# A change to a kernel

A Trainium2 kernel in raw Bass. Each change is traced through the code before it is run; then its result is given, and at the end why.

## The inputs

From the reference program:

~~~python
D_MODEL = 1024
BATCH = 1
SEQ = 512
DEPTH = 1
DEC_BATCH = 8
DEC_SEQ = 1
PAST_LEN = 1024
PAGE_SIZE = 128
HEAD_DIM = 64
POOL_WINDOWS = (2, 4, 8, 16)
POOL_WIDTH = D_MODEL // 4
POOL_GROUP = POOL_WIDTH // len(POOL_WINDOWS)
POOL_STATE = max(POOL_WINDOWS) - 1
NSA_WIDTH = D_MODEL // 2
NSA_HEADS = NSA_WIDTH // HEAD_DIM
NSA_KV_HEADS = 2
NSA_REP = NSA_HEADS // NSA_KV_HEADS
N_BRANCH = 3
CMP_BLOCK = 32
CMP_STRIDE = 16
CMP_HIDDEN = 2 * HEAD_DIM
SEL_BLOCK = 64
SEL_TOPK = 16
CMP_PER_SEL = SEL_BLOCK // CMP_STRIDE
WINDOW = 512
FORCE_BONUS = 1000.0
MEM_LEN = 256
MEM_WIDTH = D_MODEL - POOL_WIDTH - NSA_WIDTH
MEM_HEADS = 4
MEM_HEAD_DIM = MEM_WIDTH // MEM_HEADS
ROPE_DIM = HEAD_DIM // 4
ROPE_THETA = 500000.0
N_EXPERT_GROUPS = 4
EXPERTS_PER_GROUP = 8
TOP_K_INNER = 2
EXPERT_FF = 512
Q_BLOCK = 128
N_KV_SLOTS = 4
NSA_KV_WIDTH = N_BRANCH * 2 * NSA_KV_HEADS * HEAD_DIM
GATE_WIDTH = NSA_HEADS * N_BRANCH
EPS = 1e-6
~~~

The reference program's inputs, by name, type and shape:

~~~text
x_prompt: float32 [1, 512, 1024]
x_sample: float32 [8, 1, 1024]
cache_kv: float32 [1, 80, 128, 4, 2, 64]
cache_win: float32 [1, 8, 512, 2, 2, 64]
state_pool: float32 [1, 8, 15, 256]
cache_mem_kv: float32 [1, 8, 256, 2, 4, 64]
page_table: int32 [8, 8]
mem_prompt: float32 [1, 256, 1024]
g_attn: float32 [1, 1024]
w_in: float32 [1, 1024, 1816]
g_q: float32 [1, 64]
g_k: float32 [1, 3, 64]
pe_cmp: float32 [1, 2, 32, 64]
w_cmp1: float32 [1, 2, 2048, 128]
w_cmp2: float32 [1, 2, 128, 64]
w_pool: float32 [1, 4, 64, 64]
s_pool: float32 [1, 256]
g_mem: float32 [1, 1024]
w_mem_kv: float32 [1, 1024, 512]
g_mq: float32 [1, 64]
g_mk: float32 [1, 64]
g_mix: float32 [1, 1024]
w_out: float32 [1, 1024, 1024]
g_ffn: float32 [1, 1024]
w_router1: float32 [1, 1024, 4]
b_router1: float32 [1, 4]
w_router2: float32 [1, 1024, 4, 8]
b_router2: float32 [1, 4, 8]
w_gate: float32 [1, 4, 8, 1024, 512]
w_up: float32 [1, 4, 8, 1024, 512]
w_down: float32 [1, 4, 8, 512, 1024]
~~~

## The kernel

This version passes the check below. Parts that the changes do not touch are left out, as marked.

~~~python
from contextlib import ExitStack
import concourse.bass as bass
from concourse import mybir
F32 = mybir.dt.float32
BF16 = mybir.dt.bfloat16
I32 = mybir.dt.int32
U32 = mybir.dt.uint32
ALU = mybir.AluOpType
ACT = mybir.ActivationFunctionType
AX = mybir.AxisListType
P = 128
D = 1024
KD = D // P
T = 512
NB = 8
PAST = 1024
PAGE = 128
HD = 64
R, G = 4, 2
H = R * G
MEM = 256
# ... lines 22 to 29 left out
NC_P = T // 16 - 1
NC_S = PAST // 16 - 1
NSEQ = NB + 1
N_ITEMS = 2 + TILES + 1
ORDER = [0, 1, NB] + list(range(2, NB))
HALVES = [(s, hf) for s in ORDER for hf in range(2 if s < NB else 1)]
KP = ORDER.index(NB)
U0, Q0, K0, M0, V0, G0 = 0, 256, 768, 1152, 1408, 1792
ZW = 1816
ZC = ZW // 4
# ... lines 40 to 43 left out
KF = FF // P
# ... lines 45 to 49 left out
UNIT = KD * FF
HALF = UNIT // 2
RING = 11
PARTS = 4 * KD * CAP + 2 * FF + D
C_ID = 0
C_CAUS = C_ID + P
C_CADD = C_CAUS + P
C_CMUL = C_CADD + TILES * 32
# ... lines 58 to 60 left out
C_ONE = C_UP + P
C_RG = C_ONE + P
C_S8 = C_RG + 64
# ... lines 64 to 75 left out
TURN = [3, 2, 1, 0]
# ... lines 77 to 83 left out
def constants():
# ... lines 85 to 100 left out
    for w, win in enumerate(WINDOWS):
# ... lines 102 to 104 left out
        before = ((tout + P - tin < win) & (tout + P - tin > 0)) / np.float32(win)
        first = ((tin <= tout) & (tout - tin < win)) / np.minimum(tout + 1, win).astype(np.float32) - eye
# ... lines 107 to 138 left out
    def then(self, ins):
        self.n += 1
        ins.then_inc(self.sem, 1)
        self.eng.wait_ge(self.sem, self.n)
class Kernel:
    def __init__(self, nc, ins, outs):
        self.nc, self.ins, self.outs = nc, ins, outs
# ... lines 146 to 161 left out
    def c(self, at, n, rows=P):
        return self.consts[0:rows, at:at + n]
# ... lines 164 to 169 left out
    def project(self):
        nc, I, O = self.nc, self.ins, self.outs
        st = ExitStack()
        first, sample = 2, 3
# ... lines 174 to 178 left out
        early = self.w_b[:, 0:6 * ZW].rearrange("p (k n) -> p k n", n=ZW)
        late, xT, junk, g_head, stat, scratch, xbuf = self.front_parts(
            (2 * ZW, 2 * KD * P, 2 * (V0 - Q0), V0 - Q0 + HD * MH, n_items * 4, D, 3 * D))
        late = late.rearrange("p (k n) -> p k n", n=ZW)
# ... lines 183 to 194 left out
        S = lambda n: self.sem(n, st)
# ... lines 196 to 219 left out
        def in_psum(t, a):
            if t < first:
                return pz[:, t, :]
            return self.ps[32 * a:32 * a + NB, 6 + a // 2, 0:ZC] if t == sample else pz[:, a, 0:ZC]
        def sync(sp):
# ... lines 225 to 227 left out
            sp.dma_start(self.consts[:, C_ID:C_ID + P], I["consts"][:, C_ID:C_ID + P]).then_inc(ident_in, 16)
# ... lines 229 to 231 left out
            for j in range(4):
                sp.dma_start(early[:, 2 * j:2 * j + 2, :] if j < 3 else late[:, :, :], I["w_in"].rearrange("(p k) n -> p k n", k=KD)[:, 2 * j:2 * j + 2, :]).then_inc(win_in[j], 16)
# ... lines 234 to 257 left out
            for n in range(first, n_items):
# ... lines 259 to 265 left out
                dst = kv[at:at + r, :].rearrange("p (b s c) -> p b s c", b=2, s=2)
                sp.dma_start(dst[:, :, 0, :], k3(t, r)[:, 0:2, :]).then_inc(kv_stored, 16)
                sp.wait_ge(z_ready, done(n + 1))
                sp.dma_start(dst[:, :, 1, :], v3(t, r)[:, 0:2, :]).then_inc(kv_stored, 16)
# ... lines 270 to 272 left out
                else:
                    dst = O["win_s"].rearrange("(b n) c -> b n c", b=NB)[:, T - 1, :]
                    sp.dma_start(dst[:, 0:128], k3(t, r)[:, 2, :]).then_inc(stored, 16)
                    sp.dma_start(dst[:, 128:256], v3(t, r)[:, 2, :]).then_inc(stored, 16)
# ... lines 277 to 279 left out
        def gpsimd(pool):
            pool.wait_ge(win_in[3], 16)
            src = I["cache_win"].rearrange("(b n) c -> b (n c)", b=NB)
            dst = O["win_s"].rearrange("(b n) c -> b (n c)", b=NB)
            w = (T - 1) * 256
            pool.dma_start(dst[:, 0:w].rearrange("b (a n) -> b a n", a=7), src[:, 256:256 + w].rearrange("b (a n) -> b a n", a=7)).then_inc(self.moved, 16)
            src = I["state_pool"].rearrange("(b n) c -> b (n c)", b=NB)
            dst = O["pool_s"].rearrange("(b n) c -> b (n c)", b=NB)
            pool.dma_start(dst[:, 0:(STATE - 1) * 256], src[:, 256:STATE * 256]).then_inc(self.moved, 16)
        def vector(dve):
# ... lines 290 to 298 left out
            def take_x(t):
# ... lines 300 to 305 left out
                nc.vector.tensor_tensor(turned_rows(t)[:, :, 0:r], pt[:, :, 0:r], g_cols[:, 1 if t < first else 0, :].unsqueeze(2).broadcast_to([P, KD, r]),
                                        ALU.mult).then_inc(xT_ready, 1)
            def heads(t, lo, hi, part):
# ... lines 309 to 315 left out
                dve.wait_ge(sq_ready, part + 1)
                ch.then(nc.vector.tensor_reduce(gs, junk[0:r, t % 2, lo * HD:hi * HD].rearrange("p (n d) -> p n d", d=HD), AX.X, ALU.add))
                nc.vector.tensor_scalar(gs, gs, 1.0 / HD, EPS, ALU.mult, ALU.add).then_inc(gms_ready, 1)
                dve.wait_ge(grms_ready, part + 1)
                ch.then(nc.vector.reciprocal(gs, gs))
                ch.then(nc.vector.tensor_tensor(b3, b3, gs.unsqueeze(2).broadcast_to([r, n, HD]), ALU.mult))
                last = nc.vector.tensor_tensor(buf, buf, g_head[0:r, V0 - Q0:V0 - Q0 + w] if t < first else g_head[0:r, lo * HD:hi * HD], ALU.mult)
                if t < first or lo > 0:
# ... lines 324 to 330 left out
                if t == first:
# ... lines 332 to 350 left out
        def scalar(act):
# ... lines 352 to 355 left out
            def keep(t, a):
                act.wait_ge(z_in_psum, done(t) + a + 1)
                dst = memz[:, t, :] if t < first else zt(t)[0:rows[t], a * ZC:(a + 1) * ZC]
                if t != sample:
                    nc.scalar.activation(dst, in_psum(t, a), ACT.Copy, scale=stat[0:rows[t], t, 3:4]).then_inc(z_ready, 1)
                else:
                    nc.scalar.copy(dst, in_psum(t, a)).then_inc(z_ready, 1)
            def squares(t, lo, hi, part):
# ... lines 364 to 367 left out
            def roots(t, lo, hi, part):
                act.wait_ge(gms_ready, part + 1)
# ... lines 370 to 400 left out
        def tensor(pe):
            def turn(t):
# ... lines 403 to 409 left out
                for k in range(KD):
                    ins = nc.tensor.transpose(pt[:, k, 0:r], x[0:r, k:D:KD], self.c(C_ID, r, r))
                ins.then_inc(xT_in_psum, 1)
            def bank_free(t, a):
                if t == first and a < 2:
                    pe.wait_ge(z_ready, a + 1)
                if t > sample:
                    pe.wait_ge(z_ready, done(first if t == sample + 1 else t - 1) + a + 1)
            def product(t, a, k):
                r = rows[t]
                rhs = w_in[k][:, a * ZC:(a + 1) * ZC] if t >= first else w_mem[:, k, :]
# ... lines 421 to 425 left out
            for t in range(n_items):
                if first < t < n_items - 1:
                    turn(t + 1)
                pe.wait_ge(xT_ready, t + 1)
                if t < first:
# ... lines 431 to 436 left out
                elif t == first or t == sample:
                    for a in range(4):
                        bank_free(t, a)
                    for k in range(KD):
                        if t == first and k % 2 == 0:
# ... lines 442 to 444 left out
                        if t == first and k == 5:
# ... lines 446 to 453 left out
    def load_half(self, sp, i):
        s, hf = HALVES[i]
        dst = self.raw[:, i % 4, :, :, :]
        if s == NB:
            for c in range(2):
                sp.dma_start(dst[:, c, :, 0:256], self.outs["kv_p"][256 * c:256 * c + 256, 0:256].rearrange("(p t) c -> p t c", t=2)).then_inc(self.kv_in[i % 4], 16)
            return
        src = self.ins["cache_kv"].rearrange("(g p t) c -> g p (t c)", p=64, t=2)
        for pg in range(4):
            at = sp.value_load(self.pages[0:1, bass.ds(s * NB + 4 * hf + pg, 1)], min_val=0, max_val=src.shape[0] - 1)
            half = slice(64 * (pg % 2), 64 * (pg % 2) + 64)
            sp.dma_start(dst[half, pg // 2, :, :].rearrange("p t c -> p (t c)"),
                         src[bass.ds(at, 1), :, :].rearrange("g p c -> (g p) c")).then_inc(self.kv_in[i % 4], 16)
# ... lines 467 to 473 left out
    def stream(self):
        nc, I, O = self.nc, self.ins, self.outs
        st = ExitStack()
        S = lambda n: self.sem(n, st)
        raw, w1 = self.raw, self.w1
        kvc = self.xg.rearrange("p u (c a t d) -> p u c a t d", c=2, a=4, t=2)
        NG3 = 3 * G * NC_S
        xk, KsT, KwT, KmT, gxk, _, xv, gxv, _, Q, Qm, w2, w2pad, imp, scb, sst, kTn, gat, g64, hbias, zb, _, winK, memK = self.front_parts(
            (3072, 1024, 512, 512, NG3, 182, 3072, NG3, 290, NB * 72, 2 * NB * 36, 128, 256, 96, 64, 16, 16, 24, 3, 2, 256, 35, 1024, 1024))
        XT = [a.rearrange("p (s g r m) -> p s g r m", s=3, g=G, r=8) for a in (xk, xv)]
        gx = [gxk, gxv]
        gt = self.os_buf[:, 0:2 * NG3].rearrange("p (q n) -> p q n", q=2)
        KmT = KmT.rearrange("p (a n) -> p a n", a=2)
        winK = self.winK = winK.rearrange("p (u j c) -> p u j c", u=2, j=4)
        memK = self.memK = memK.rearrange("p (u j c) -> p u j c", u=2, j=2)
        Qm = Qm.rearrange("p (a n) -> p a n", a=2)
        w2, w2pad, kTn = (a.rearrange("p (q n) -> p q n", q=2) for a in (w2, w2pad, kTn))
        scb, gat, g64 = scb[0:64, :], gat[0:NB, :], g64[0:64, :]
        sst = sst[0:64, :].rearrange("p (a b) -> p a b", a=4)
        imp = imp[0:64, :].rearrange("p (a b) -> p a b", a=6)
# ... lines 494 to 496 left out
        wk_in, mk_in = self.wk_in, self.mk_in = tuple([S(f"{n}_in{j}") for j in range(2)] for n in ("wk", "mk"))
        v_in, w_in_, zeroed, steps_d, vs_ready, xt_cleared, pe_ready = (S(n) for n in (
            "v_in", "cmp_w_in", "zeroed", "stream_dve", "vs_ready", "xt_cleared", "pe_ready"))
        small_in_psum, q_ready, turned, out_a, out_d, sorted_ = (S(n) for n in (
            "small_in_psum", "q_ready", "turned", "out_a", "out_d", "sorted"))
        hid_in_psum, hx_ready, he_ready, gel_ready, kc_in_psum, vc_in_psum, kc_ready, vc_ready = (S(n) for n in (
            "hid_in_psum", "hx_ready", "he_ready", "gel_ready", "kc_in_psum", "vc_in_psum", "kc_ready", "vc_ready"))
        gate_out, gate_in, gclamp, gexp, gsig = (S(n) for n in ("gate_out", "gate_in", "gclamp", "gexp", "gsig"))
# ... lines 505 to 512 stand in the diff
        first = {s: sum(units[r] for r in ORDER[:j]) for j, s in enumerate(ORDER)}
        NUNIT = sum(units.values())
# ... lines 515 to 520 stand in the diff
        def half_free(eng, i):
            eng.wait_ge(sorted_, i + 1)
            eng.wait_ge(vs_ready, sum(s < NB for s, _ in HALVES[:i + 1]))
            eng.wait_ge(turned, after_half(i))
        late = self.w_a[:, 2048:6144]
        Vm = [self.w_a[:, at:at + 2048].rearrange("p (b j d) -> p b j d", b=4, j=2) for at in (6144, 0)]
        ssb, swb, smb = late[0:64, 0:1040], late[0:64, 1040:1568], late[0:32, 2400:2656]
        pTw = late[:, 1568:1824].rearrange("p (a b) -> p a b", a=4)
        pTm = late[:, 1824:1888].rearrange("p (a b) -> p a b", a=2)
        pTs = late[:, 1888:2400].rearrange("p (a b) -> p a b", a=8)
        dgn = late[0:64, 2656:2784].rearrange("p (a b) -> p a b", a=2)
        nw = late[0:NB, 2784:2912].rearrange("p (a b) -> p a b", a=2)
# ... lines 533 to 550 stand in the diff
                if j == 0:
                    at = (2 * G) * NC_S + NC_P + 1
                    ch.then(nc.vector.tensor_copy(hbias[:, q:q + 1], ps[:, 6 + q, at:at + 1]))
                x, t = gx[q], gt[:, q, :]
                ch.then(nc.vector.tensor_scalar(x, ps[:, 6 + q, 0:NG3], hbias[:, q:q + 1], None, ALU.add))
                ch.then(nc.vector.tensor_tensor(t, x, x, ALU.mult))
                ch.then(nc.vector.tensor_scalar(t, t, 0.044715, 1.0, ALU.mult, ALU.add))
# ... lines 558 to 560 left out
            def keep_k(j):
                dve.wait_ge(kc_in_psum, j + 1)
                nc.vector.tensor_copy(kcT[:, 3 * j:3 * j + 3, 0:NC_S], ps[:, 6, 0:3 * NC_S].rearrange("p (s n) -> p s n", s=3)).then_inc(kc_ready, 1)
            def keep_v(j):
                dve.wait_ge(vc_in_psum, j + 1)
                nc.vector.tensor_copy(vc[0:NC_S, 3 * j:3 * j + 3, :], ps[0:NC_S, 7, 0:384].rearrange("p (s n) -> p s n", s=3)).then_inc(vc_ready, 1)
# ... lines 567 to 575 left out
            nc.vector.tensor_copy(kTn[:, :, :], cmp_[:, 48:64].rearrange("p (a b) -> p a b", a=2))
            for g in range(G):
                half = slice(64 * g, 64 * g + 64)
                nc.vector.tensor_copy(Q[half, :].rearrange("p (b x) -> p b x", x=72)[:, :, g:g + 2 * R:2],
                                      cmp_[half, 0:32].rearrange("p (r b) -> p b r", r=R))
                for hp in range(2):
                    h = 2 * hp + g
                    ins = nc.vector.tensor_copy(Qm[half, hp, :].rearrange("p (b x) -> p b x", x=36)[:, :, h:h + 1],
                                                cmp_[half, 32 + 8 * hp:40 + 8 * hp].unsqueeze(2))
# ... lines 585 to 588 left out
            def peak(j, rows, src, mark):
                ch.then(nc.vector.tensor_reduce(sst[0:rows, j, 0:1], src, AX.X, ALU.max))
                ch.then(nc.vector.tensor_scalar(sst[0:rows, j, 1:2], sst[0:rows, j, 0:1], -SCALE, None, ALU.mult))
                marks[mark] = ch.n
            def weights(j, rows, probs, gate, mark):
                ch.then(nc.vector.reciprocal(sst[0:rows, j, 3:4], sst[0:rows, j, 2:3]))
                if gate is None:
                    ch.then(nc.vector.tensor_scalar(probs, probs, sst[0:rows, j, 3:4], None, ALU.mult))
                else:
                    ch.then(nc.vector.tensor_scalar(probs, probs, sst[0:rows, j, 3:4], gate, ALU.mult, ALU.mult))
                if mark:
                    marks[mark] = ch.n
            for s in ORDER[1:3]:
                out(s)
            for j in range(2):
                a, b, c = ORDER[3 * j + 3:3 * j + 6]
                gelu(j, 0)
                out(a)
                gelu(j, 1)
                out(b)
                keep_k(j)
                keep_v(j)
# ... lines 611 to 624 stand in the diff
            weights(1, 32, smb[:, :], None, None)
# ... lines 626 to 631 stand in the diff
            ch.then(nc.vector.tensor_reduce(imp[:, 0, :], hid[0:64, 0:64].rearrange("p (n k) -> p n k", k=4), AX.X, ALU.add))
            ch.then(nc.vector.tensor_reduce(sst[:, 0, 0:1], imp[:, 0, 1:15], AX.X, ALU.min))
# ... lines 634 to 650 stand in the diff
            marks["sp"] = ch.n
            gelu(2, 1)
            keep_v(2)
            dve.wait_ge(o_in_psum, 4)
            nc.vector.tensor_copy(oa, win0[:, 0:256]).then_inc(oT_ready, 1)
            dve.wait_ge(os_in_psum, 1)
            nc.vector.tensor_copy(self.o_s[:, 0:512], ps[0:NB, 4, :])
# ... lines 658 to 675 left out
        def gpsimd(pool):
# ... lines 677 to 680 left out
            def take_vs(i):
                s, hf = HALVES[i]
                if s < NB:
                    nc.gpsimd.tensor_copy(Vs[:, s, 2 * hf:2 * hf + 2, :, :].rearrange("p c t d -> p (c t) d"),
# ... lines 685 to 693 left out
            nc.gpsimd.memset(Q, 0.0).then_inc(zeroed, 1)
            nc.gpsimd.memset(Qm[:, :, :], 0.0).then_inc(zeroed, 1)
            nc.gpsimd.memset(w2pad[:, :, :], 0.0).then_inc(zeroed, 1)
            nc.gpsimd.memset(scb[:, :], 0.0).then_inc(zeroed, 1)
            nc.gpsimd.memset(imp[:, :, :], 0.0).then_inc(zeroed, 1)
            def sort(i):
                s, hf = HALVES[i]
                self.half_in(pool, i)
                r, h = HALVES[i - 2]
                pool.wait_ge(turned, first[r] + 2 * h + 2)
# ... lines 704 to 721 left out
            with nc.allow_non_contiguous_dma("192 gates"):
                for b in range(NB):
                    pool.dma_start(g64[H * b:H * b + H, :], self.gate_dram[b].rearrange("(q c) -> c q", q=3)).then_inc(gate_in, 16)
            for i in range(6, len(HALVES)):
                sort(i)
            pool.wait_ge(turned, NUNIT)
            nc.gpsimd.memset(zb2, 0.0).then_inc(zeroed, 1)
        def scalar(act):
# ... lines 730 to 740 stand in the diff
                    self.load_new_keys(act, s + 2)
            def tanh(j, q):
                act.wait_ge(hx_ready, 2 * j + q + 1)
                nc.scalar.activation(gt[:, q, :], gt[:, q, :], ACT.Tanh, scale=0.7978845608028654).then_inc(he_ready, 1)
            out(0)
            act.wait_ge(gclamp, 1)
            nc.scalar.activation(gat[:, :], gat[:, :], ACT.Exp, scale=-1.0).then_inc(gexp, 1)
            for s in ORDER[1:3]:
                out(s)
            for j in range(2):
                a, b, c = ORDER[3 * j + 3:3 * j + 6]
                tanh(j, 0)
                out(a)
                tanh(j, 1)
# ... lines 755 to 763 stand in the diff
            act.wait_ge(steps_d, marks["cmax"])
            nc.scalar.activation(scb[:, 0:NC_S], scb[:, 0:NC_S], ACT.Exp, bias=sst[:, 0, 1:2], scale=SCALE,
                                 accum_out=sst[:, 0, 2:3]).then_inc(es, 1)
            act.wait_ge(steps_d, marks["smax"])
            nc.scalar.activation(ssb[:, 0:1025], ssb[:, 0:1025], ACT.Exp, bias=sst[:, 3, 1:2], scale=SCALE,
                                 accum_out=sst[:, 3, 2:3]).then_inc(es, 1)
            act.wait_ge(pT_in_psum, 1)
            nc.scalar.copy(late[:, 1568:1824], ps[:, 5, 0:256])
            nc.scalar.copy(pTc[0:NC_S, :], ps[0:NC_S, 5, 256:320])
            nc.scalar.copy(late[:, 1824:1888], ps[:, 5, 448:512])
            nc.scalar.copy(nw[:, 1, :], ps[0:NB, 5, 384:448]).then_inc(pT_ready, 1)
            act.wait_ge(pT_in_psum, 2)
            nc.scalar.copy(late[:, 1888:2400], ps[:, 4, :])
            nc.scalar.copy(nw[:, 0, :], hid[0:NB, 256:320]).then_inc(pT_ready, 1)
            tanh(2, 1)
            act.wait_ge(om_in_psum, 4)
            nc.scalar.copy(om, ps[:, 0, :]).then_inc(om_ready, 1)
            act.wait_ge(os_in_psum, 1)
            nc.scalar.copy(self.o_s[:, 512:768], ps[0:NB, 5, 0:256])
        def tensor(pe):
# ... lines 784 to 792 stand in the diff
                    for c in range(4):
                        src = kvc[:, i % 2, c % 2, 2 * (u % 2) + c // 2, :, :].rearrange("p t d -> p (t d)")
                        ins = nc.tensor.transpose(dst[:, 128 * c:128 * c + 128], src, ident(P))
                elif u < 6:
                    i = half_of[s, u - 4]
                    for c in range(4):
                        ins = nc.tensor.transpose(dst[:, 128 * c:128 * c + 128], raw[:, i % 4, c // 2, c % 2, 256:384], ident(P))
                elif u == 6:
                    pe.wait_ge(wk_in[s % 2], 16 * (s // 2 + 1))
                    for c in range(4):
                        ins = nc.tensor.transpose(dst[:, 128 * c:128 * c + 128], winK[:, s % 2, c, :], ident(P))
                else:
                    pe.wait_ge(mk_in[s % 2], 16 * (s // 2 + 1))
                    for c in range(4):
                        ins = nc.tensor.transpose(dst[:, 128 * c:128 * c + 128], memK[:, s % 2, c % 2, 128 * (c // 2):128 * (c // 2) + 128], ident(P))
                ins.then_inc(turned, 1)
            def small():
                for r in range(R):
                    nc.tensor.transpose(cmp_[:, 8 * r:8 * r + 8], z[0:NB, smp, Q0 + 128 * r:Q0 + 128 * r + 128], ident(NB))
                for j in range(2):
                    nc.tensor.transpose(cmp_[:, 32 + 8 * j:40 + 8 * j], z[0:NB, smp, M0 + 128 * j:M0 + 128 * j + 128], ident(NB))
                for j in range(2):
                    ins = nc.tensor.transpose(cmp_[:, 48 + 8 * j:56 + 8 * j], z[0:NB, smp, K0 + 128 * (j + 1):K0 + 128 * (j + 2)], ident(NB))
                ins.then_inc(small_in_psum, 1)
            def compress(j, q, taps):
                if taps[0] == 0:
                    last = ORDER[3 * j + 2]
                    upto = first[last] + min(4, units[last])
                    pe.wait_ge(out_a, upto // 2)
                    pe.wait_ge(out_d, upto // 2)
                    if j == 0:
                        pe.wait_ge(self.w1_in, 32)
                        pe.wait_ge(pe_ready, 2)
                        pe.wait_ge(q_ready, 1)
                    else:
                        pe.wait_ge(kc_ready if q == 0 else vc_ready, j)
                for l in taps:
                    ins = nc.tensor.matmul(ps[:, 6 + q, 0:NG3], w1[:, q, l, :],
                                           XT[q][:, :, :, l % 8, l // 8:l // 8 + NC_S].rearrange("p s g m -> p (s g) m"), start=(l == 0), stop=(l == 15))
                if l == 15:
# ... lines 833 to 854 stand in the diff
                gk = gx[0].rearrange("p (s g n) -> p g s n", s=3, g=G)
                for g in range(G):
                    ins = nc.tensor.matmul(ps[:, 6, 0:3 * NC_S], w2pad[:, g, :], gk[:, g, :, :], start=(g == 0), stop=(g == 1))
                ins.then_inc(kc_in_psum, 1)
            def blocks_v(j):
                pe.wait_ge(gel_ready, 2 * j + 2)
                for c in range(3 * G):
                    ins = nc.tensor.matmul(ps[0:NC_S, 7, 64 * c:64 * c + 64], gx[1][:, NC_S * c:NC_S * c + NC_S], w2[:, 1, :], start=True, stop=True)
                ins.then_inc(vc_in_psum, 1)
            for j, s in enumerate(ORDER):
                before = None if j == 0 or ORDER[j - 1] == NB else ORDER[j - 1]
                for u in range(min(4, units[s])):
                    turn(s, u)
# ... lines 868 to 881 stand in the diff
                if j in (2, 5):
                    compress(j // 3, 0, range(16))
                    compress(j // 3, 1, range(16))
                if j in (4, 7):
# ... lines 886 to 905 stand in the diff
                nc.tensor.transpose(ps[:, 5, 64 * j:64 * j + 64], swb[:, 128 * j:128 * j + 128], ident(64))
            nc.tensor.matmul(ps[0:NB, 5, 384:448], self.c(C_S8, NB, 64), dgn[:, 1, :], start=True, stop=True)
# ... lines 908 to 918 stand in the diff
            pe.wait_ge(v_in, 16 * 2 * NB)
            pe.wait_ge(vs_ready, 2 * NB)
            pe.wait_ge(pT_ready, 1)
            for b in range(NB):
                nc.tensor.matmul(o(b), nw[:, 1, heads(b)], z[0:NB, smp, V0 + 256:V0 + 384], **add)
# ... lines 924 to 929 stand in the diff
                    if j == 1 and b >= NB - 4:
                        ins.then_inc(om_in_psum, 1)
            pe.wait_ge(pT_ready, 2)
            for b in range(NB):
                nc.tensor.matmul(o(b), nw[:, 0, heads(b)], z[0:NB, smp, V0 + 128:V0 + 256], **add)
            for j in range(4):
# ... lines 936 to 942 left out
            for b in range(NB):
                ins = nc.tensor.matmul(o(b), pTc[0:NC_S, heads(b)], vc[0:NC_S, place[b], :], **add)
                if b >= NB - 4:
                    ins.then_inc(o_in_psum, 1)
            for n, (src, bank, wide) in ((1, (om, 5, 256)), (0, (oa, 4, 128))):
# ... lines 948 to 951 left out
                for c in range(H if n == 0 else MH):
                    for u in range(2):
                        v = src[:, wide * u + (64 * (c % 2) if n == 0 else 64 * c):][:, 0:64]
# ... lines 955 to 1007 left out
    def load_mix(self, sp):
        I = self.ins
        sp.dma_start(self.w_pool, I["w_pool"].rearrange("(a p) d -> p a d", a=2)).then_inc(self.mix_consts_in, 16)
        sp.dma_start(self.state[0:NB * STATE, :], I["state_pool"]).then_inc(self.mix_consts_in, 16)
        with self.nc.allow_non_contiguous_dma("1280 gains"):
            for a, n, src in ((KD, 2, 2 * D), (0, KD, 0)):
                sp.dma_start(self.cols[:, a:a + n], I["mix_rows"][src:src + n * P].rearrange("(k p) -> p k", p=P)).then_inc(self.cols_in, 16)
# ... lines 1015 to 1020 left out
    def attend(self):
        nc, I, O = self.nc, self.ins, self.outs
        st = ExitStack()
        S = lambda n: self.sem(n, st)
        ps, z = self.ps, self.z
# ... lines 1026 to 1038 left out
        ident, ones = self.c(C_ID, P), self.c(C_ONE, P)
        (mz_in, gclamp, gexp, steps, turned, out_a, out_d) = (S(n) for n in (
            "mz_in", "gate_clamped", "gate_exp", "attend_dve", "qk_turned", "qk_out_a", "qk_out_d"))
        (scores, peaks, exps, factors, weighed, weighed_d, p_turned, p_turned_d, pT_a, pT_d, valued, o_out) = (S(n) for n in (
            "scores", "peaks", "exps", "factors", "weighed", "weighed_d", "p_turned", "p_turned_d", "pT_a", "pT_d", "valued", "o_out"))
        (r_in_psum, rT_a, rT_d, y_in_psum, y_out, y_squared, s_in_psum, os_out, rs_out, ys_in_psum, ys_out) = (S(n) for n in (
            "r_in_psum", "rT_a", "rT_d", "y_in_psum", "y_out", "y_squared", "s_in_psum", "os_out", "rs_out", "ys_in_psum", "ys_out"))
        (squared, ssq_in_psum, ms_ready, root_ready, inverted, scaled, normed, piece_in_psum, piece_out, gained) = (S(n) for n in (
# ... lines 1047 to 1058 left out
        units = [(t, kind, rs) for t in TURN
                 for kind, rs in [("cmp", range(R))] + [("sel", range(r, r + fit[t])) for r in range(0, R, fit[t])]
                 + [("mem", range(R))] + [("win", range(r, r + fit[t])) for r in range(0, R, fit[t])]]
        NU = len(units)
        values = [(t, kind, k) for t in TURN for kind in ("cmp", "sel", "mem", "win") for k in range(t + 1 if kind in ("sel", "win") else 1)]
        NV = len(values)
        need = [max(u for u in range(NU) if units[u][0:2] == values[v][0:2]) for v in range(NV)]
# ... lines 1066 to 1069 left out
        for p, t in enumerate(TURN):
            base, n, more, k = units.index((t, "cmp", range(R))), R // fit[t], R // fit[TURN[p + 1]] + 1 if p + 1 < TILES else 0, t + 2
# ... lines 1072 to 1077 left out
        before_u = {u: last_of[(TURN[pos[t] - back(kind)], kind)] for u, (t, kind, _) in enumerate(units) if pos[t] >= back(kind)}
        half = 256
        misc_at = {"ssq1": 12, "turn": 13, "y": 14, (0, 0): 15, (0, 1): 16, (0, 2): 17, "ssq0": 19, "ssq2": 20, (0, 3): 21, (1, 0): 25, "ssq3": 26, (1, 1): 27, (1, 2): 28, (1, 3): 28}
        misc = list(misc_at)
        misc_before = lambda v: sum(at < v for at in misc_at.values())
        misc_in = lambda v: [m for m in misc if misc_at[m] == v]
        ended = lambda v: sum(e < v for e in end_of)
        squares = (1, 0, 2, 3, 4)
        pieces = [m for m in misc if m not in ("turn", "y", "ssq0", "ssq1", "ssq2", "ssq3")]
        def misc_read(eng, n):
            use = misc[n - 1] if n else None
            if use == "turn":
                eng.wait_ge(os_out, 1)
            elif use == "y":
                eng.wait_ge(ys_out, 1)
            elif use in pieces:
                eng.wait_ge(piece_out, pieces.index(use) + 1)
            elif use:
                eng.wait_ge(ms_ready, squares.index(int(use[3])) + 2)
        def shape(u):
            t, kind, rs = units[u]
            return {"cmp": (4, NC_P, 32), "mem": (2, MEM, MEM)}.get(kind, (len(rs), (t + 1) * P, (t + 1) * P))
# ... lines 1100 to 1102 left out
        def prob(u):
            t, kind, rs = units[u]
# ... lines 1105 to 1156 left out
        def tensor(pe):
            for n, (srcs, _) in enumerate(pre):
                if n == len(pre) - 1:
                    pe.wait_ge(mz_in, 32)
                if n >= 2:
                    pe.wait_ge(out_d if n % 2 else out_a, n // 2)
                for c, src in enumerate(srcs):
                    ins = nc.tensor.transpose(ps[:, 4 + n % 2, 128 * c:128 * c + 128], src, ident)
                ins.then_inc(turned, 1)
            def score(u):
                t, kind, rs = units[u]
                q = slice(t * P, (t + 1) * P)
                if u >= 2:
                    pe.wait_ge(exps, u - 1)
                b = 2 * (u % 2)
                last = {}
                if kind == "cmp":
                    for r in range(R):
                        for g in range(G):
                            hs = slice(64 * g, 64 * g + 64)
                            ins = nc.tensor.matmul(ps[:, b + g, 32 * r:32 * r + NC_P], qT[hs, r, q], self.kcT[hs, KP, 0:NC_P], start=True, stop=True)
                            last[g] = ins
                elif kind == "mem":
                    for h in range(MH):
                        hs = slice(64 * (h % 2), 64 * (h % 2) + 64)
                        hp = h // 2
                        ins = nc.tensor.matmul(ps[:, b + h % 2, MEM * hp:MEM * hp + MEM], qmT[hs, hp, q], mkT[hs, hp, :], start=True, stop=True)
                        last[h % 2] = ins
                else:
                    w = (t + 1) * P
                    for i, r in enumerate(rs):
                        for g in range(G):
                            hs = slice(64 * g, 64 * g + 64)
                            ins = nc.tensor.matmul(ps[:, b + g, w * i:w * i + w], qT[hs, r, q], kT[hs, int(kind == "win"), 0:w], start=True, stop=True)
                            last[g] = ins
                last[0].then_inc(scores, 1)
                ins.then_inc(scores, 1)
            def turn(v):
                t, kind, k = values[v]
                w = (t + 1) * P
                for j in (1, 0):
# ... lines 1198 to 1200 left out
                    for c in range(4):
                        if kind == "cmp":
                            ins = nc.tensor.transpose(ps[0:NC_P, 4 + j, 128 * c:128 * c + 128], probC[:, t % 2, j, 32 * c:32 * c + NC_P], ident)
                        elif kind == "mem":
                            ins = nc.tensor.transpose(ps[:, 4 + j, 128 * c:128 * c + 128], probM[:, t % 2, j, 128 * c:128 * c + 128], ident)
                        else:
                            ins = nc.tensor.transpose(ps[:, 4 + j, 128 * c:128 * c + 128], probS[:, int(kind == "win"), j, w * c + 128 * k:w * c + 128 * k + 128], ident)
# ... lines 1208 to 1300 left out
            pe.wait_ge(out_a, PRE_A)
            pe.wait_ge(out_d, PRE_D)
# ... lines 1303 to 1332 left out
        def vector(dve):
            ch = Chain(dve, steps)
            nc.vector.tensor_scalar(gate[:, :, :], z[:, 0:TILES, G0:G0 + 24], -80.0, None, ALU.max).then_inc(gclamp, 1)
            for n in range(1, len(pre), 2):
                dve.wait_ge(turned, n + 1)
                if n in queries:
                    nc.vector.tensor_scalar(pre[n][1], ps[:, 5, :], -SCALE, None, ALU.mult).then_inc(out_d, 1)
                else:
                    nc.vector.tensor_copy(pre[n][1], ps[:, 5, :]).then_inc(out_d, 1)
# ... lines 1342 to 1345 left out
            def peak(u):
                t, kind = units[u][0:2]
                n, w, s = shape(u)
                b = 2 * (u % 2)
                dve.wait_ge(scores, 2 * u + 2)
                if u >= 6:
                    dve.wait_ge(weighed, u - 5)
                sc = view(ps[:, b:b + 2, :], u)
                if kind == "cmp":
                    mask = self.c(C_CADD + 32 * t, NC_P).unsqueeze(1).broadcast_to([P, R, NC_P])
                    for j in range(2):
                        ins = nc.vector.tensor_tensor(sc[:, j, :, :], sc[:, j, :, :], mask, ALU.subtract)
                    ch.then(ins)
                elif kind != "mem":
                    d = sc[:, :, :, t * P:(t + 1) * P]
                    ch.then(nc.vector.tensor_tensor(d, d, self.c(C_CAUS, P).unsqueeze(1).unsqueeze(1).broadcast_to([P, 2, n, P]), ALU.subtract))
                top = stt[:, u % 6, 0, 0:2 * n]
                low = nc.vector.tensor_reduce(top.rearrange("p (j n) -> p j n", j=2), sc, AX.X, ALU.min)
                if kind != "cmp":
                    low.then_inc(peaks, 1)
                else:
                    ch.then(low)
                    pr = prob(u)
                    if u in before_u:
                        dve.wait_ge(p_turned, before_u[u] + 1)
                    for j in range(2):
                        ins = nc.vector.tensor_tensor(pr[:, j, :, :], sc[:, j, :, :], top[:, 4 * j:4 * j + 4].unsqueeze(2).broadcast_to([P, 4, NC_P]), ALU.subtract)
                    ins.then_inc(peaks, 1)
            def factor(u):
# ... lines 1375 to 1378 left out
                if kind == "cmp":
                    pr = prob(u)
                    mask = self.c(C_CMUL + 32 * t, NC_P).unsqueeze(1).broadcast_to([P, R, NC_P])
# ... lines 1382 to 1483 left out
        def scalar(act):
            act.wait_ge(gclamp, 1)
            nc.scalar.activation(gate[:, :, :], gate[:, :, :], ACT.Exp, scale=-1.0).then_inc(gexp, 1)
            for n in range(0, len(pre), 2):
                act.wait_ge(turned, n + 1)
                nc.scalar.activation(pre[n][1], ps[:, 4, :], ACT.Copy, scale=-SCALE if n in queries else 1.0).then_inc(out_a, 1)
# ... lines 1490 to 1512 left out
            def take(v):
# ... lines 1514 to 1518 left out
                nc.scalar.copy(pT[0:rows, v % 2, 0, :], ps[0:rows, 4, :]).then_inc(pT_a, 1)
            def out(p):
# ... lines 1521 to 1524 left out
                nc.scalar.copy(mT[:, 6:8, t * P:t * P + P], ps[:, 7, 0:256].rearrange("p (k n) -> p k n", k=2)).then_inc(o_out, 1)
# ... lines 1526 to 1532 left out
            nc.scalar.copy(rT[:, 0, 0:T], ps[:, 6, :]).then_inc(rT_a, 1)
# ... lines 1534 to 1570 left out
    def mix(self):
        nc, I, O = self.nc, self.ins, self.outs
        st = ExitStack()
        S = lambda n: self.sem(n, st)
        ps = self.ps
# ... lines 1576 to 1583 left out
        room, at = self.front[:, 4 * D + KD * NTOK:], 0
# ... lines 1585 to 1638 left out
        def tensor(pe, last_ssq):
            ident = lambda n: self.consts[0:n, C_ID:C_ID + n]
# ... lines 1641 to 1721 left out
        def scalar(act):
            def route(i):
# ... lines 1724 to 1727 left out
                nc.scalar.copy(hT[:, i % 2, :, 0:r], ps[:, 4:6, :].rearrange("p a (k t) -> p (a k) t", t=P)[:, :, 0:r]).then_inc(hT_ready, 1)
# ... lines 1729 to 1901 left out
    def load_unit(self, sp, u, parts=(0, 1)):
        n, m = u // 3, u % 3
        if m < 2:
            src = self.ins[("w_gate", "w_up")[m]].rearrange("(e p k) f -> e p k f", p=P, k=KD)[n]
            for j in parts:
                sp.dma_start(self.gate_or_up(u, j), src[:, 4 * j:4 * j + 4, :]).then_inc(self.unit_in[j][u % RING], 16)
        else:
            src = self.ins["w_down"].rearrange("(e h p j) d -> e p h j d", h=2, p=P, j=KF // 2)[n]
            for j in parts:
                sp.dma_start(self.down_half(u, j), src[:, j, :, :]).then_inc(self.unit_in[j][u % RING], 16)
# ... lines 1912 to 1915 left out
    def experts(self):
        nc, I, O = self.nc, self.ins, self.outs
        st = ExitStack()
        S = lambda n: self.sem(n, st)
        ps, xg, xg_in, unit_in = self.ps, self.xg, self.xg_in, self.unit_in
# ... lines 1921 to 1933 left out
        place = {3 * n + m: i for i, (n, m) in enumerate(uses)}
# ... lines 1935 to 1950 left out
        def sync(sp):
# ... lines 1952 to 1954 left out
            for u in again:
                n, m = (u - RING) // 3, (u - RING) % 3
                sp.wait_ge(first_half, place[u - RING] + 1)
# ... lines 1958 to 1998 left out
        def tensor(pe):
            def turn(out, rows, chunks):
                m, w = rows.shape
                ident = self.consts[0:m, C_ID:C_ID + m]
                for k in range(chunks):
                    dst, src = ps[:, out, m * k:m * k + m], rows[:, k:w:chunks]
# ... lines 2005 to 2092 left out
        def vector(dve):
# ... lines 2094 to 2114 left out
            with needed(dve):
# ... lines 2116 to 2118 left out
                place = o_place.rearrange("p (j n) -> p j n", j=6)
# ... lines 2120 to 2197 left out
    def run(self):
        nc = self.nc
        sb = self.sb
        with self.stack:
# ... lines 2202 to 2212 left out
            self.ps = self.stack.enter_context(nc.psum_tensor("ps", [P, 8, 512], F32))
# ... lines 2214 to 2231 left out
            room = sb("room", [P, FRONT + (TILES + 1) * ZW])
# ... lines 2233 to 2235 left out
            late = 2 * UNIT + PARTS
# ... lines 2237 to 2284 left out
    ins = {k: nc.dram_tensor(f"in_{k}", v.shape, mybir.dt.from_np(v.dtype), kind="ExternalInput").ap() for k, v in arrays.items()}
# ... lines 2286 to 2294 left out
~~~

## The check

Each version is built for the chip and then run in the instruction-level simulator with its race detector on. The run must end, and the outputs must be finite and agree with the reference within bounds. A version can fail by a data race, a semaphore race, a deadlock, NaN or inf, wrong values, a read of memory that it has not written, or a refusal by the build. The simulator fills memory that was never written with NaN and refuses most reads of bytes that still belong to an earlier tile. The race detector takes semaphore waits and drains, with what follows from them, as order. Queue order serves between TensorE's matmuls and transposes, except in the row-tile case below; on another engine it does not order a compute instruction's write after an earlier compute instruction's read, whatever the distance. It also counts as data races, when nothing orders them, two engines on one PSUM bank and 32-partition quadrant, reads included; two matmuls from different row tiles of one tiling mode into one bank and quadrant; and two Pool instructions in which different Q7 cores both read or both write the same 16 partitions, the cores being counted from each operand's start partition. A wait on an engine's compute instruction covers its earlier compute instructions. Most reads of SBUF or PSUM bytes last written under another tensor's name are refused, padding included.

## Change 1, to the kernel above

~~~diff
--- before.py
+++ after.py
@@ -505,8 +505,9 @@
         om_in_psum, om_ready = S("om_in_psum"), S("om_ready")
         scored, cs_in_psum, ec, pc, imp_in_psum, es, ps_ready, pT_in_psum, pT_ready, o_in_psum, oT_ready, os_in_psum = (S(n) for n in (
             "scored", "cs_in_psum", "ec", "pc", "imp_in_psum", "es", "ps_ready", "pT_in_psum", "pT_ready", "o_in_psum", "oT_ready", "os_in_psum"))
+        win_taken, sel_taken = S("win_taken"), S("sel_taken")
         ps, z = self.ps, self.z
-        sel0, win0, misc, hid, cmp_ = ps[:, 0:2, :], ps[:, 2, :], ps[:, 3, :], ps[:, 6, :], ps[:, 7, :]
+        win0, misc, hid, cmp_ = ps[:, 2, :], ps[:, 3, :], ps[:, 6, :], ps[:, 7, :]
         kcT, vc = self.kcT, self.vc
         smp = TILES
         units = {s: 8 if s < NB else 2 for s in ORDER}
@@ -515,6 +516,9 @@
         half_of = {h: i for i, h in enumerate(HALVES)}
         slot_of = {s: j % 3 for j, s in enumerate(ORDER)}
         place = {s: j for j, s in enumerate(ORDER)}
+        early = units[ORDER[0]]
+        bank_of = [4 + n % 2 if n < early else (4, 5, 2)[(n - early) % 3] for n in range(NUNIT)]
+        earlier = [max((m for m in range(n) if bank_of[m] == bank_of[n]), default=None) for n in range(NUNIT)]
         def after_half(i):
             s, hf = HALVES[i]
             return first[s] + (2 if s == NB else 5 + hf)
@@ -533,18 +537,19 @@
         oa, om = late[:, 2912:3168], late[:, 3168:3680]
         pTc = late[0:64, 3680:3744]
         zb2 = late[0:1, 3744:4000].bitcast(BF16)
+        tops = late[0:64, 4000:4017]
         marks = {}
         def vector(dve):
             ch = Chain(dve, steps_d)
             def out(s):
                 for u in range(1, units[s], 2):
                     dve.wait_ge(turned, first[s] + u + 1)
+                    src = ps[:, bank_of[first[s] + u], :]
                     if u < 4:
                         dst = XT[u % 2][:, slot_of[s], :, :, 32 * (u // 2):32 * (u // 2) + 32]
-                        src = ps[:, 5, :].rearrange("p (g m r) -> p g r m", g=G, r=8)
+                        src = src.rearrange("p (g m r) -> p g r m", g=G, r=8)
                     else:
                         dst = KsT[:, 512:1024] if u == 5 else KmT[:, :, :].rearrange("p a n -> p (a n)")
-                        src = ps[:, 5, :]
                     nc.vector.tensor_copy(dst, src).then_inc(out_d, 1)
             def gelu(j, q):
                 dve.wait_ge(hid_in_psum, 2 * j + q + 1)
@@ -611,14 +616,18 @@
                 out(c)
             gelu(2, 0)
             dve.wait_ge(scored, NB)
-            ch.then(nc.vector.tensor_copy(smb[:, :], misc[64:96, 128:384]))
+            ch.then(nc.vector.tensor_copy(smb[:, :], ps[96:128, 0, 0:MEM]))
             peak(1, 32, smb[:, :], "mmax")
             nc.vector.memset(swb[:, 0:1], 0.0)
-            nc.vector.tensor_copy(swb[:, 1:512], win0[64:128, 1:512])
+            nc.vector.tensor_copy(ssb[:, 1024:1025], misc[0:64, 64:65])
             ch.then(nc.vector.tensor_copy(swb[:, 512:513], misc[0:64, 65:66]))
+            dve.wait_ge(win_taken, 2)
+            peak(2, 64, swb[:, 1:513], "wmax")
             keep_k(2)
-            peak(2, 64, swb[:, 1:513], "wmax")
-            dve.wait_ge(cs_in_psum, 1)
+            dve.wait_ge(sel_taken, 4)
+            ch.then(nc.vector.tensor_reduce(tops[:, 0:2 * PAST // PAGE].rearrange("p (c k) -> p c k", c=4),
+                                            ssb[:, 0:PAST].rearrange("p (c t k j) -> p c k t j", c=4, t=2, k=4), AX.XY, ALU.max))
+            dve.wait_ge(cs_in_psum, 2)
             ch.then(nc.vector.tensor_copy(scb[:, 0:NC_S], misc[0:64, 0:NC_S]))
             peak(0, 64, scb[:, 0:NC_S], "cmax")
             dve.wait_ge(es, 1)
@@ -626,6 +635,9 @@
             dve.wait_ge(es, 3)
             weights(0, 64, scb[:, 0:NC_S], None, "pc")
             dve.wait_ge(gate_in, 16 * NB)
+            weights(2, 64, swb[:, 1:513], g64[:, 2:3], None)
+            ch.then(nc.vector.tensor_scalar(dgn[:, 1, :], self.c(C_ID, 64, 64), swb[:, 512:513], None, ALU.mult))
+            marks["wp"] = ch.n
             dve.wait_ge(imp_in_psum, 1)
             ch.then(nc.vector.tensor_scalar(scb[:, 0:NC_S], scb[:, 0:NC_S], g64[:, 0:1], None, ALU.mult))
             marks["cg"] = ch.n
@@ -634,17 +646,14 @@
             ch.then(nc.vector.scalar_tensor_tensor(imp[:, 1, 1:15], imp[:, 0, 1:15], sst[:, 0, 0:1], self.c(C_BLK, 14, 64), ALU.is_equal, ALU.mult))
             ch.then(nc.vector.tensor_reduce(sst[:, 0, 1:2], imp[:, 1, 1:15], AX.X, ALU.max))
             ch.then(nc.vector.tensor_scalar(imp[:, 2, 1:15], self.c(C_BLK, 14, 64), sst[:, 0, 1:2], NEG, ALU.is_equal, ALU.mult))
+            ch.then(nc.vector.tensor_tensor(tops[:, 0:16], tops[:, 0:16], imp[:, 2, :], ALU.add))
+            nc.vector.tensor_copy(tops[:, 16:17], ssb[:, 1024:1025])
             for par in range(2):
-                out4 = ssb[:, 0:1024].rearrange("p (c t k j) -> p c t k j", c=4, t=2, k=4)
-                in4 = sel0[0:64, :, :].rearrange("p a (c t k j) -> p (a c) t k j", c=2, t=2, k=4)
+                out4 = ssb[:, 0:1024].rearrange("p (c t k j) -> p c t k j", c=4, t=2, k=4)[:, :, par, :, :]
                 mask = imp[:, 2, :].rearrange("p (c k) -> p c k", c=4).unsqueeze(3).broadcast_to([64, 4, 4, 32])
-                nc.vector.tensor_tensor(out4[:, :, par, :, :], in4[:, :, par, :, :], mask, ALU.add)
-            ch.then(nc.vector.tensor_copy(ssb[:, 1024:1025], misc[0:64, 64:65]))
-            peak(3, 64, ssb[:, 0:1025], "smax")
-            dve.wait_ge(es, 2)
-            weights(2, 64, swb[:, 1:513], g64[:, 2:3], None)
-            ch.then(nc.vector.tensor_scalar(dgn[:, 1, :], self.c(C_ID, 64, 64), swb[:, 512:513], None, ALU.mult))
-            marks["wp"] = ch.n
+                ins = nc.vector.tensor_tensor(out4, out4, mask, ALU.add)
+            ch.then(ins)
+            peak(3, 64, tops[:, 0:17], "smax")
             dve.wait_ge(es, 4)
             weights(3, 64, ssb[:, 0:1025], g64[:, 1:2], None)
             ch.then(nc.vector.tensor_scalar(dgn[:, 0, :], self.c(C_ID, 64, 64), ssb[:, 1024:1025], None, ALU.mult))
@@ -730,11 +739,12 @@
             def out(s):
                 for u in range(0, units[s], 2):
                     act.wait_ge(turned, first[s] + u + 1)
+                    src = ps[:, bank_of[first[s] + u], :]
                     if u < 4:
                         dst = XT[u % 2][:, slot_of[s], :, :, 32 * (u // 2):32 * (u // 2) + 32]
-                        src = ps[:, 4, :].rearrange("p (g m r) -> p g r m", g=G, r=8)
+                        src = src.rearrange("p (g m r) -> p g r m", g=G, r=8)
                     else:
-                        dst, src = KsT[:, 0:512] if u == 4 else KwT[:, :], ps[:, 4, :]
+                        dst = KsT[:, 0:512] if u == 4 else KwT[:, :]
                     nc.scalar.copy(dst, src).then_inc(out_a, 1)
                 if s + 2 < NB:
                     act.wait_ge(turned, first[s] + 8)
@@ -755,9 +765,15 @@
                 out(b)
                 out(c)
             tanh(2, 0)
+            act.wait_ge(scored, NB)
+            for g in range(2):
+                nc.scalar.copy(swb[32 * g:32 * g + 32, 1:512], ps[64:96, g, 1:512]).then_inc(win_taken, 1)
             act.wait_ge(steps_d, marks["mmax"])
             nc.scalar.activation(smb[:, :], smb[:, :], ACT.Exp, bias=sst[0:32, 1, 1:2], scale=SCALE,
                                  accum_out=sst[0:32, 1, 2:3]).then_inc(es, 1)
+            for g in range(2):
+                for hf in range(2):
+                    nc.scalar.copy(ssb[32 * g:32 * g + 32, 512 * hf:512 * hf + 512], ps[32 * hf:32 * hf + 32, g, :]).then_inc(sel_taken, 1)
             act.wait_ge(steps_d, marks["wmax"])
             nc.scalar.activation(swb[:, 1:513], swb[:, 1:513], ACT.Exp, bias=sst[:, 2, 1:2], scale=SCALE,
                                  accum_out=sst[:, 2, 2:3]).then_inc(es, 1)
@@ -784,9 +800,9 @@
             ident = lambda n, at=0: self.consts[at:at + n, C_ID + at:C_ID + at + n]
             def turn(s, u):
                 n = first[s] + u
-                if n >= 2:
-                    pe.wait_ge(out_d if n % 2 else out_a, n // 2)
-                dst = ps[:, 4 + n % 2, :]
+                if earlier[n] is not None:
+                    pe.wait_ge(out_d if earlier[n] % 2 else out_a, earlier[n] // 2 + 1)
+                dst = ps[:, bank_of[n], :]
                 if u < 4:
                     i = half_of[s, u // 2]
                     pe.wait_ge(sorted_, i + 1)
@@ -833,22 +849,21 @@
                     ins.then_inc(hid_in_psum, 1)
             add = dict(start=False, stop=False, skip_group_check=True)
             def score(s, part):
-                q = Q[:, 64 * s:64 * s + 64]
-                if part == 0:
+                g = s // 4
+                q = Q[:, 64 * s + 32 * g:64 * s + 32 * g + 32]
+                if part == 1:
                     if s == 0:
                         pe.wait_ge(q_ready, 1)
                     pe.wait_ge(out_a, (first[s] + 8) // 2)
                     pe.wait_ge(out_d, (first[s] + 8) // 2)
-                    nc.tensor.matmul(sel0[0:64, 0, :], q, KsT[:, 0:512], **add)
-                    nc.tensor.matmul(win0[64:128, :], q, KwT[:, :], **add)
-                elif part == 1:
-                    nc.tensor.matmul(sel0[0:64, 1, :], q, KsT[:, 512:1024], **add)
-                elif part == 2:
+                    nc.tensor.matmul(ps[0:32, g, :], q, KsT[:, 0:512], **add)
+                    nc.tensor.matmul(ps[32:64, g, :], q, KsT[:, 512:1024], **add)
+                    nc.tensor.matmul(ps[64:96, g, :], q, KwT[:, :], **add)
                     for a in range(2):
-                        nc.tensor.matmul(misc[64:96, 128:384], Qm[:, a, 32 * s:32 * s + 32], KmT[:, a, :], **add)
-                else:
+                        nc.tensor.matmul(ps[96:128, 0, 0:MEM], Qm[:, a, 32 * s:32 * s + 32], KmT[:, a, :], **add)
+                elif part == 3:
                     for a in range(2):
-                        ins = nc.tensor.matmul(misc[0:64, 64 + a:65 + a], q, kTn[:, a, s:s + 1], **add)
+                        ins = nc.tensor.matmul(misc[32 * g:32 * g + 32, 64 + a:65 + a], q, kTn[:, a, s:s + 1], **add)
                     ins.then_inc(scored, 1)
             def blocks_k(j):
                 pe.wait_ge(gel_ready, 2 * j + 1)
@@ -868,14 +883,13 @@
                     if before is not None:
                         score(before, u)
                 if s == NB:
-                    score(before, 2)
                     score(before, 3)
                 for u in range(4, units[s]):
                     turn(s, u)
                 if j == 0:
                     pe.wait_ge(zeroed, 6)
                     pe.wait_ge(self.z_kept, self.z_chunks)
-                    for a in range(4):
+                    for a in (0, 1, 3):
                         nc.tensor.matmul(ps[:, a, :], zb[0:1, 0:128], zb[0:1, :], start=True, stop=False, skip_group_check=True)
                     pe.wait_ge(self.heads_done, N_ITEMS - TILES + 1)
                     small()
@@ -886,20 +900,23 @@
                     blocks_k(j // 3 - 1)
                     blocks_v(j // 3 - 1)
             compress(2, 0, range(16))
-            for part in range(4):
-                score(NB - 1, part)
+            score(NB - 1, 1)
+            score(NB - 1, 3)
             compress(2, 1, range(4))
             blocks_k(2)
             compress(2, 1, range(4, 6))
             pe.wait_ge(kc_ready, 3)
-            for b in range(NB):
-                ins = nc.tensor.matmul(misc[0:64, 0:NC_S], Q[:, 64 * b:64 * b + 64], kcT[:, place[b], 0:NC_S], start=False, stop=False, skip_group_check=True)
-            ins.then_inc(cs_in_psum, 1)
-            compress(2, 1, range(6, 10))
+            for i in range(4):
+                for g in range(2):
+                    b = 4 * g + i
+                    ins = nc.tensor.matmul(misc[32 * g:32 * g + 32, 0:NC_S], Q[:, 64 * b + 32 * g:64 * b + 32 * g + 32], kcT[:, place[b], 0:NC_S], **add)
+                    if i == 3:
+                        ins.then_inc(cs_in_psum, 1)
+            compress(2, 1, range(6, 9))
             pe.wait_ge(steps_d, marks["pc"])
             nc.tensor.matmul(hid[0:64, 0:64], self.c(C_RG, 64, 64), scb[:, :], start=True, stop=True).then_inc(imp_in_psum, 1)
-            compress(2, 1, range(10, 16))
-            pe.wait_ge(steps_d, marks["wp"])
+            compress(2, 1, range(9, 16))
+            pe.wait_ge(steps_d, marks["cg"])
             for j in range(2):
                 nc.tensor.transpose(ps[:, 5, 448 + 32 * j:480 + 32 * j], smb[:, 128 * j:128 * j + 128], ident(32))
             for j in range(4):
@@ -908,11 +925,8 @@
             nc.tensor.transpose(ps[0:NC_S, 5, 256:320], scb[:, 0:NC_S], ident(64)).then_inc(pT_in_psum, 1)
             pe.wait_ge(zeroed, 7)
             nc.tensor.matmul(win0, zb2[0:1, 0:128], zb2[0:1, :], start=True, stop=False, skip_group_check=True)
+            pe.wait_ge(sel_taken, 4)
             nc.tensor.matmul(ps[:, 0, :], zb2[0:1, 0:128], zb2[0:1, :], start=True, stop=False, skip_group_check=True)
-            pe.wait_ge(steps_d, marks["sp"])
-            for j in range(8):
-                nc.tensor.transpose(ps[:, 4, 64 * j:64 * j + 64], ssb[:, 128 * j:128 * j + 128], ident(64))
-            nc.tensor.matmul(hid[0:NB, 256:320], self.c(C_S8, NB, 64), dgn[:, 0, :], start=True, stop=True).then_inc(pT_in_psum, 1)
             at = lambda b, n: slice(32 * (b % 4), 32 * (b % 4) + n)
             heads = lambda b: slice(8 * b, 8 * b + 8)
             o = lambda b: win0[at(b, 8), 128 * (b // 4):128 * (b // 4) + 128]
@@ -924,6 +938,10 @@
             for j in range(4):
                 for b in range(NB):
                     nc.tensor.matmul(o(b), pTw[:, j, heads(b)], Vw[:, b, j, :], **add)
+            pe.wait_ge(steps_d, marks["sp"])
+            for j in range(8):
+                nc.tensor.transpose(ps[:, 4, 64 * j:64 * j + 64], ssb[:, 128 * j:128 * j + 128], ident(64))
+            nc.tensor.matmul(hid[0:NB, 256:320], self.c(C_S8, NB, 64), dgn[:, 0, :], start=True, stop=True).then_inc(pT_in_psum, 1)
             for j in range(2):
                 for b in range(NB):
                     ins = nc.tensor.matmul(ps[at(b, 4), 0, 256 * (b // 4):256 * (b // 4) + 256], pTm[:, j, 4 * b:4 * b + 4], Vm[b // 4][:, b % 4, j, :], **add)
~~~

### Trace

1. The hunks in order.
- Semaphores `win_taken` and `sel_taken` are new, and `sel0` goes.
- `bank_of` and `earlier` send turn units from n=8 on over banks 4, 5, 2.
- `tops = late[0:64, 4000:4017]` is new.
- Vector `out` reads `bank_of`.
- The vector tail takes memory scores from bank 0 rows 96:128. It no longer copies windows or selected scores, reduces block tops, moves `wp` before `cg`, and masks `ssb` in place.
- Scalar `out` reads `bank_of`, and ACT copies window and selected scores out of PSUM.
- `turn` waits by `earlier`.
- `score` uses 32-row outputs in banks 0 and 1.
- Zeroing covers banks 0, 1, 3.
- `cs_in_psum` now counts 2. The PE wait `wp` becomes `cg`, a `sel_taken` wait is added, and the `ssb` transposes move after the window products.

2. Do the turn banks stay ordered? `ORDER` is 0,1,8,2..7, so `early`=8 and NUNIT=66. n=0,1 have no earlier unit. n=2 has earlier 0, giving `out_a` 1, as before. n=8 (bank 4) has earlier 6, giving `out_a` 4. n=9 (bank 5) has 7, giving `out_d` 4. n=10 is bank 2 with `None`. n=11 (bank 4) has 8, giving `out_a` 5. n=12 (bank 5) has 9, giving `out_d` 5. n=65 has (57)%3=0, bank 4, earlier 62, giving `out_a` 32. Every `first[s]` is even, so unit parity equals the reader's parity. Each bank is rewritten only after its one reader finished.

3. n=10 carries no wait. Is bank 2 free of the projection's z chunks? n=10 is s=1, u=2, issued after the j==0 block with `pe.wait_ge(self.z_kept, self.z_chunks)`. The old zero matmul on bank 2 stood behind that same line, so the PE queue has the order it needs.

4. Which readers share a bank at one time? From n=8 on, three consecutive units sit in three banks. ACT on n=8 in bank 4 ends before PE writes n=11, and DVE reads n=11 after `turned`. No pair overlaps.

5. Do the score rows still match? Q writes columns 72b+g+2r; the slice at 64s holds them at 8s..8s+7. The new slice begins 32·(s//4) later, so the rows are 8(s%4). For s=0 that is rows 0..7, bank 0; for s=5, g=1, rows 8..15, bank 1; for s=7, rows 24..31. ACT copies `ps[32 * hf:..., g, :]` to `ssb[32 * g:...]`, so s=5 lands at row 40 = 8·5. Halves hf 0/1 match KsT 0:512 and 512:1024. Window rows 64:96 go the same way. Memory rows are 4s within 32, all in `ps[96:128, 0, 0:MEM]`.

6. Accumulation: every score has start=False. Banks 0, 1, 3 are zeroed by a 128-row start=True matmul, so all bits are set over zeros. No other start goes to those banks until the zb2 matmul. All the scores' K are 128 rows, and their outputs begin at 0/32/64/96, so column tiles differ while the row tile is one.

7. Are part 1 reads of KsT/KwT/KmT protected? It waits `out_a` and `out_d` at (first+8)//2. The next write, `out` of u≥4, needs a `turned` count issued after score parts 1 and 3. For s=NB with two units, u=1 runs part 1 and the explicit `score(before, 3)` follows. Sequence 7 calls 1 and 3 at the end. No sequence misses a part.

8. PSUM conflicts after `scored`≥8: DVE reads bank 0 quadrant 3 while ACT reads banks 0/1 quadrant 2, then quadrants 0 and 1. The PSUM page of the Trainium skill counts collisions per bank × quadrant, so these are apart. DVE reads bank 3 columns 64, 65; the PE cs matmuls into bank 3 wait `kc_ready` 3, incremented by `keep_k(2)`, which comes later on DVE. That wait covers both copies.

9. The zb2 start on bank 0: ACT reads end by `sel_taken` 4 (earlier window copies covered). The DVE memory copy ends before `cg`, waited above. Bank 2: the last unit there is n=64, read by ACT as `out_a` 33; score(7,1) waited 33. Bank 5 last holds n=63 and bank 4 last holds n=65, both under `out_d` 33.

10. SBUF between ACT and DVE: ACT writes swb columns 1:512, DVE columns 0 and 512, disjoint. `peak(2)` waits `win_taken` 2 and its own chain. The ACT exp over 1:513 waits `wmax`. For ssb, DVE reduces after `sel_taken` 4, and the ACT exp waits `smax`. Column 1024 is written before several chained steps. All are ordered.

11. The `tops` operand: ssb 0:1024 splits c=4, t=2, k=4, j=32. The permuted view has four free dims (256, 32, 128, 1), which fits the 4-D operand form that the SBUF page gives apart from the partition count. AX.XY leaves [64,4,4] into 16 columns. Bytes 4000:4017 lie past zb2's end at 4000 and inside late's 4096. Adding a mask constant over a block commutes with max, so `smax` equals the old maximum; column 16 brings the new key. Its unchained copy is followed by `ch.then(ins)` before the peak reads it.

12. In-place masks: par 0 and 1 touch disjoint columns, the imp mask is chained before, and the last chained one covers the first.

13. `es` order on ACT is mmax, wmax, cmax, smax. `weights(2)` comes after `es` 3, covering `es` 2. `cg` lies after `wp` on the chain, so the swb transposes and `dgn[:, 1]` are covered, and so is scb scaled by the gate.

14. Is there a cycle? ACT: tanh(2,0), scored, window copies, mmax (DVE needs only scored), sel copies, wmax (DVE needs window copies), cmax (DVE needs cs; PE needs keep_k(2), after wmax). DVE then waits imp; PE needs pc, already past. smax needs only DVE. ACT then takes `pT_in_psum` 1, PE runs the window products, waits sp (needs `es` 4, before ACT's pT copies), transposes, and ACT takes 2. No cycle. The 2 for `cs_in_psum` is reached: i==3 for each g.

15. The moved transposes go to bank 4 and the dgn product to bank 6. Neither clears bits of banks 2 or 0 while those groups are open. The imp reads of bank 6 precede `sp`.

16. Any use of `sel0` in the omitted lines, and the total of semaphores, cannot be seen. The printed lines have none left.

17. Weighing: no printed line gives a fault. The riskiest new access is bank 2 taken by turns at n=10 with no `earlier` wait, closed by the `z_kept` wait in the j==0 block. Next is the zb2 start over bank 0, closed by `pe.wait_ge(sel_taken, 4)` together with `cg`. The forecast is that this version should pass.

Verdict before the run: it passes the check (chance of passing: 85 in 100).

### Result

The version passed the check. It also gave the right result on a Trainium2 chip.

## Why change 1 passed

A near version failed with a data race:

~~~text
RaceCondition: Single-core race (core 0)
READ(room) without proper synchronization with prior op WRITE(room) which is DVE instruction #203, but this READ is only synchronized with DVE instructions through #202.
Prior Instruction I-427 : DVE TensorScalarPtr wait:S[imp_in_psum_100]>=1 out=[dt.float32@room_set+11052:[[22596, 64], [1, 63]]] in=[dt.float32@room_set+11052:[[22596, 64], [1, 63]], dt.float32@room_set+11172:[[22596, 64], [1, 1]]] op0=AluOpType.mult reverse0=False op1=AluOpType.bypass reverse1=False apply_transpose=False is_tensor_scalar_addr=False is_scalar_tensor_tensor=False is_tensor_tensor_scan=False negate_second_output=False  update:S[stream_dve_71]++1
[cut]
~~~

From that version to this one:

~~~diff
--- before.py
+++ after.py
@@ -917,5 +917,5 @@
             nc.tensor.matmul(hid[0:64, 0:64], self.c(C_RG, 64, 64), scb[:, :], start=True, stop=True).then_inc(imp_in_psum, 1)
             compress(2, 1, range(9, 16))
-            pe.wait_ge(steps_d, marks["wp"])
+            pe.wait_ge(steps_d, marks["cg"])
             for j in range(2):
                 nc.tensor.transpose(ps[:, 5, 448 + 32 * j:480 + 32 * j], smb[:, 128 * j:128 * j + 128], ident(32))
~~~

It holds because PE waits for the later of two chain marks. The change puts `marks["wp"] = ch.n` ahead of the multiply `scb[:, 0:NC_S], g64[:, 0:1]`, whose mark is `cg`. Before the change `wp` was taken later, so a wait on it also covered the gate multiply.

PE reads both results after one wait: the window weights and `dgn[:, 1, :]`, then `scb` in `nc.tensor.transpose(ps[0:NC_S, 5, 256:320], scb[:, 0:NC_S], ident(64))`. Waiting on `marks["cg"]` covers all of them, since every step between is chained.

The near version differs only in waiting on `marks["wp"]`. Its message names DVE instruction #203, a multiply with `imp_in_psum` >= 1 over 64 rows and 63 columns in place: the `cg` multiply. The read was synchronized only through #202, which by program order is the `dgn[:, 1, :]` step that sets `wp`. The reading instruction is cut from the message; it is likely the `scb` transpose.

The deciding rule comes from the message and the check's text: a wait orders an engine's instructions up to the one it covers, not the next. The skill pages say engines run in parallel unless a semaphore orders them, so the near version's read could take an unscaled `scb` on a chip too (not run).

The trace in hindsight. The forecast was right. Step 13 decided it: `cg` lies after `wp` on the chain, so the swb transposes, `dgn[:, 1]` and the gated `scb` are all covered. The near version shows this was the live risk, while step 17 ranked bank 2 at n=10 and the zb2 start on bank 0 above it.

Step 11 has one wrong unit: 4000:4017 in `late[0:64, 4000:4017]` are columns (elements), not bytes, and so are the 4000 and 4096 it compares them with; the disjointness it argues stands.

Step 16 left `sel0` in omitted lines and the semaphore total open; the pass settles that the build accepts both. It also settles that the five-dimension reduce view of step 11 is accepted, and the chip run gave right values with it.

To carry over. When a chained vector step and its mark are moved past another, recheck each wait on that mark: list every buffer read behind the wait and confirm that the mark waited on is now the latest of their writers.
